# A change to a kernel

A Trainium2 kernel in raw Bass. Each change is traced through the code before it is run; then its result is given, and at the end why.

## The inputs

From the reference program:

~~~python
D_MODEL = 1024
BATCH = 1
SEQ = 512
DEPTH = 2
CONV_WIDTH = 3
A_WIDTH = D_MODEL // 2
A_HEADS = 8
B_WIDTH = D_MODEL // 2
POOL_WINDOWS = (2, 4, 8, 16)
N_POOL_GROUPS = len(POOL_WINDOWS)
POOL_GROUP = B_WIDTH // N_POOL_GROUPS
EVEN_IN = 3 * A_WIDTH + B_WIDTH
HEAD_DIM = 64
N_HEADS = D_MODEL // HEAD_DIM
DILATED_PAIRS = ((128, 1), (512, 4), (2048, 16))
N_REL_BUCKETS = 32
REL_MAX_DISTANCE = 2048
D_FF = 2816
EPS = 1e-6
MASK_VALUE = -1e30
N_EVEN = (DEPTH + 1) // 2
N_ODD = DEPTH // 2
kernel_name = "hybrid_conv_pool_dilated_attn_trunk"
_drawn_inputs = setup_inputs
def setup_inputs(seed: int = 0) -> dict:
    key = jax.random.key(seed)
    ks = jax.random.split(key, 20)
    f32 = jnp.float32
    def nrm(k, shape, scale):
        return jax.random.normal(k, shape, f32) * scale
    return {
        "x": nrm(ks[0], (BATCH, SEQ, D_MODEL), 1.0),
        "rel_bias": nrm(ks[1], (N_REL_BUCKETS, N_HEADS), 0.5),
        "even_norm": 1.0 + nrm(ks[2], (N_EVEN, D_MODEL), 0.02),
        "even_w_in": nrm(ks[3], (N_EVEN, D_MODEL, EVEN_IN), D_MODEL ** -0.5),
        "even_conv_w": nrm(ks[4], (N_EVEN, CONV_WIDTH, A_WIDTH), CONV_WIDTH ** -0.5),
        "even_pool_w": nrm(ks[5], (N_EVEN, N_POOL_GROUPS, POOL_GROUP, POOL_GROUP), POOL_GROUP ** -0.5),
        "even_pool_scale": 1.0 + nrm(ks[6], (N_EVEN, B_WIDTH), 0.02),
        "even_w_out": nrm(ks[7], (N_EVEN, D_MODEL, D_MODEL), D_MODEL ** -0.5),
        "odd_norm": 1.0 + nrm(ks[8], (N_ODD, D_MODEL), 0.02),
        "odd_w_qkv": nrm(ks[9], (N_ODD, D_MODEL, 3 * D_MODEL), D_MODEL ** -0.5),
        "odd_q_norm": 1.0 + nrm(ks[10], (N_ODD, HEAD_DIM), 0.02),
        "odd_k_norm": 1.0 + nrm(ks[11], (N_ODD, HEAD_DIM), 0.02),
        "odd_w_o": nrm(ks[12], (N_ODD, D_MODEL, D_MODEL), D_MODEL ** -0.5),
        "ffn_norm": 1.0 + nrm(ks[13], (DEPTH, D_MODEL), 0.02),
        "ffn_w_up": nrm(ks[14], (DEPTH, D_MODEL, 2 * D_FF), D_MODEL ** -0.5),
        "ffn_conv_w": nrm(ks[15], (DEPTH, CONV_WIDTH, 2 * D_FF), CONV_WIDTH ** -0.5),
        "ffn_conv_b": nrm(ks[16], (DEPTH, 2 * D_FF), 0.02),
        "ffn_w_down": nrm(ks[17], (DEPTH, D_FF, D_MODEL), D_FF ** -0.5),
    }
def setup_inputs(seed=0):
    import zlib
    import numpy as np
    out = dict(_drawn_inputs(seed))
    spreads = {}
    factors = {'even_pool_scale': 5.192,
     'odd_norm': 8.0,
     'odd_q_norm': 8.0,
     'odd_k_norm': 8.0,
     'ffn_norm': 3.309,
     'ffn_conv_b': 3.44}
    for name, (base, spread) in spreads.items():
        noise = np.random.default_rng([zlib.crc32(name.encode()), seed]).standard_normal(out[name].shape)
        drawn = base * np.exp(spread * noise) if base else spread * noise
        out[name] = __import__('jax').numpy.asarray(drawn.astype(out[name].dtype))
    for name, factor in factors.items():
        out[name] = (out[name] * factor).astype(out[name].dtype)
    return out
~~~

## The kernel

This version passes the check below. Parts that the changes do not touch are left out, as marked.

~~~python
from contextlib import ExitStack
import math
import numpy as np
import concourse.bass as bass
from concourse import mybir
F32 = mybir.dt.float32
F32R = mybir.dt.float32r
I32 = mybir.dt.int32
ALU = mybir.AluOpType
ACT = mybir.ActivationFunctionType
P = 128
SEQ = 512
D = 1024
KT = D // P
TB = SEQ // P
D_FF = 2816
FT = D_FF // P
A_WIDTH = D // 2
GROUPS = A_WIDTH // P
POOL_WINDOWS = (2, 4, 8, 16)
PAD = max(POOL_WINDOWS)
TAPS = 3
HEAD = 64
PAIRS = D // (2 * HEAD)
LAST = PAIRS - 1
DILATED = ((128, 1), (512, 4), (2048, 16))
BUCKETS = 32
REL_MAX = 2048
EPS = 1e-6
MASKED = -1e30
NVEC = SEQ + 2 * P
RING = 4
SLOT = KT * P
DOWN_SPLIT = (6, 6, 5, 5)
assert sum(DOWN_SPLIT) == FT
FULL = (SLOT,) * RING
DOWN = tuple(n * P for n in DOWN_SPLIT)
QKV = (6 * P,) * RING
U_IN = 0
U_OUT = U_IN + 4 * GROUPS
U_UP0 = U_OUT + KT
U_DOWN0 = U_UP0 + 2 * FT
U_QKV = U_DOWN0 + 4 * KT
U_WO = U_QKV + 4 * PAIRS
U_UP1 = U_WO + KT
U_DOWN1 = U_UP1 + 2 * FT
UNITS = U_DOWN1 + 4 * KT
assert all(u % RING == 0 for u in (U_OUT, U_UP0, U_DOWN0, U_QKV, U_WO, U_UP1, U_DOWN1, UNITS))
C_GAIN = 0
C_QK = C_GAIN + 4 * KT
C_CONVA = C_QK + 2
C_PSCALE = C_CONVA + TAPS * GROUPS
C_FFN = C_PSCALE + GROUPS
C_ONE = C_FFN + 2 * FT * 8
C_HEAD = C_ONE + 1
C_INV = C_HEAD + 2
C_IDENT = C_INV + GROUPS * PAD
NPAR = C_IDENT + P
MIX = 0
POOLED = 8
POOLW = 12
QT = 8
KTILE = 12
KREST = ((8, 9), (14, 15))
VT = 10
PT = 16
VW = 4 * HEAD
SCORES = sum(P * (b + 1) for b in range(TB))
PACK = [(3, 0, 512), (2, 512, 384), (0, 896, 128), (1, 1024, 256)]
MAGIC = float(0x5F3759DF)
WARM = 5
# ... lines 72 to 86 left out
RUNS = bucket_runs()
# ... lines 88 to 96 left out
class Steps:
    def __init__(self, eng, sem):
        self.eng, self.sem, self.n = eng, sem, 0
    def link(self, instruction):
        self.n += 1
        instruction.then_inc(self.sem, 1)
        self.eng.wait_ge(self.sem, self.n)
def trunk(nc, xt, params, onehot, count, rel, poolw, w_in, w_out, w_up, w_down, w_qkv, w_o, out):
    bias_rows = nc.dram_tensor("bias_rows", [2 * PAIRS, NVEC], F32, kind="Internal").ap()
    with ExitStack() as ctx:
        def sb(name, shape, dt=F32):
            return ctx.enter_context(nc.sbuf_tensor(name, shape, dt))
        def sem(name):
            return ctx.enter_context(nc.semaphore(name))
        x = sb("x", [P, KT, SEQ])
        xh = sb("xh", [P, KT, SEQ], F32R)
        xl = sb("xl", [P, KT, SEQ], F32R)
        bh = sb("bh", [P, FT, SEQ], F32R)
        bl = sb("bl", [P, FT, SEQ], F32R)
        raw = [sb(f"raw{s}", [P, SLOT]) for s in range(RING)]
        wh = [sb(f"wh{s}", [P, SLOT], F32R) for s in range(RING)]
        wl = [sb(f"wl{s}", [P, SLOT], F32R) for s in range(RING)]
        kept_h = sb("kept_h", [P, 2, P], F32R)
        kept_l = sb("kept_l", [P, 2, P], F32R)
        par = sb("par", [P, NPAR])
        rstd = sb("rstd", [P, SEQ])
        ones = sb("ones", [P, P], F32R)
        acc = sb("acc", [P, SEQ])
        sq = sb("sq", [P, SEQ])
        small = sb("small", [P, 5, 16])
        guess = sb("guess", [P, 16], I32)
        epsv = sb("epsv", [P, TB])
        gqs = sb("gqs", [P, 1])
        work = sb("work", [P, 6200])
        def tiles(sizes):
            at, views = 0, []
            for n in sizes:
                views.append(work[:, at:at + n])
                at += n
            assert at <= 6200
            return views
        front = [SEQ, SEQ + 2, SEQ, SEQ, SEQ + PAD, SEQ + PAD, SEQ, SEQ, GROUPS * P]
        hs, zc, cv, ya, pin, pa, pooled, cs, poolraw, pb = tiles(front + [SEQ + PAD])
# ... lines 140 to 146 left out
        bv_sb = sb("bv_sb", [P, NVEC])
# ... lines 148 to 154 left out
        bank = [ctx.enter_context(nc.psum_tensor(f"bank{b}", [P, SEQ], F32)) for b in range(4)]
        spt = ctx.enter_context(nc.psum_tensor("spt", [P, 3 * SEQ], F32))
        obank = ctx.enter_context(nc.psum_tensor("obank", [P, SEQ], F32))
        rbank = [spt[:, 0:SEQ], spt[:, SEQ:2 * SEQ]]
        nbank = spt[:, 2 * SEQ:3 * SEQ]
# ... lines 160 to 172 left out
        s_raw = [sem(f"s_raw{s}") for s in range(RING)]
# ... lines 174 to 177 left out
        s_hi = sem("s_hi")
        s_lo = sem("s_lo")
        s_unit = sem("s_unit")
        s_x = sem("s_x")
# ... lines 182 to 236 left out
        s_ptl = sem("s_ptl")
        s_pv = sem("s_pv")
        s_oh = sem("s_oh")
        s_of = sem("s_of")
        s_ol = sem("s_ol")
        s_kept = sem("s_kept")
        s_wo0 = sem("s_wo0")
        s_store = sem("s_store")
        s_last = [sem("s_last_left"), sem("s_last_right")]
        sides = [slice(0, SEQ // 2), slice(SEQ // 2, SEQ)]
        def col(c):
            return par[:, bass.ds(c, 1)] if not isinstance(c, int) else par[:, c:c + 1]
        def tile(buf, k):
            if isinstance(k, int):
                return buf[:, k, :]
            return buf[:, bass.ds(k, 1), :].rearrange("p a t -> p (a t)")
        def plain(ap):
            return ap.bitcast(F32)
        ident = par[:, C_IDENT:C_IDENT + P]
        def chunk(buf, kk):
            return buf[:].rearrange("p (j k n) -> p j k n", j=4, k=2)[:, :, kk, :]
        def half(h):
            return slice(h * HEAD, (h + 1) * HEAD)
        def spread(view, dims):
            return bass.AP(tensor=view.tensor, offset=view.offset, ap=[view.ap[0]] + dims)
        bhf = bh[:, :, :].rearrange("p a t -> p (a t)")
        blf = bl[:, :, :].rearrange("p a t -> p (a t)")
        def v_tile(pair):
            n = pair % 3
            at = VT * SEQ + n * TB * VW if n < 2 else PT * SEQ + SCORES
            return blf[:, at:at + TB * VW]
        def v_heads(pair, t, lo):
            start, step = t * VW + (HEAD if lo else 0), HEAD if lo else 3 * HEAD
            return spread(v_tile(pair)[:, start:start + 1], [[step, 2], [1, HEAD]])
        def heads_of(buf, which):
            return spread(buf[:, which * P:which * P + 1], [[2 * P, TB], [HEAD, 2], [1, HEAD]])
        def factors(row, which):
            c = 2 * which
            return spread(small[:, row, c:c + 1], [[4, TB], [1, 2], [0, HEAD]])
        def v_part(b):
            return bank[b][:, 2 * P:3 * P].rearrange("q (h c) -> q h c", h=2)
        def token_bank(pair, t):
            return t if pair == 0 else t % 2
        def token_done(eng, pair, t):
            if t < TB - 1:
                eng.wait_ge(s_tok, pair * (TB - 1) + t + 1)
            else:
                eng.wait_ge(s_unit, U_QKV + pair * 4 + 4)
        assert VT * SEQ + 2 * TB * VW <= KREST[1][0] * SEQ and PT * SEQ + SCORES + TB * VW <= FT * SEQ
        assert QT + 4 <= KTILE and KTILE + 4 <= PT
        assert all(MIX + PAIRS <= k < VT or VT + TB <= k < PT for pair in KREST for k in pair)
        pth = bhf[:, PT * SEQ:PT * SEQ + SCORES]
        ptl = blf[:, PT * SEQ:PT * SEQ + SCORES]
        block = ctx.enter_context(nc.Block())
        @block.sync
        def _(sp):
            def load(u, s, dst, src, first=False):
                if not first:
                    sp.wait_ge(s_lo, u - RING + 1)
                sp.dma_start(dst, src).then_inc(s_raw[s], 16)
            def pick(w, i):
                return w[bass.ds(i, 1)].rearrange("a p n -> (a p) n")
            def x_load(k):
                sp.dma_start(x[:, k, :], xt[:, k, :]).then_inc(s_xin[k], 16)
            def first_rows(k0, k1):
                return w_in[0:4, :, k0 * P:k1 * P].rearrange("j p n -> p j n")
            def half_load(u, kk, done):
                sp.dma_start(chunk(raw[u], kk), first_rows(2 * u + kk, 2 * u + kk + 1)).then_inc(done, 16)
            def pair_load(u):
                dst = raw[u][:].rearrange("p (j n) -> p j n", j=4)
                sp.dma_start(dst, first_rows(2 * u, 2 * u + 2)).then_inc(s_raw[u], 16)
            for u in range(2):
                x_load(2 * u)
# ... lines 310 to 317 left out
            x_load(7)
            sp.dma_start(par[:, C_FFN:], params[:, C_FFN:]).then_inc(s_par_b, 16)
            sp.dma_start(poolraw, poolw).then_inc(s_pool, 16)
            for u in range(2):
                sp.wait_ge(s_lo_a[u], 1)
            with sp.Fori(1, GROUPS) as i:
                for s in range(RING):
                    load(U_IN + i * 4 + s, s, raw[s][:], pick(w_in, i * 4 + s))
            def residual_loads(base, w):
                with sp.Fori(0, KT // RING) as i:
                    for s in range(RING):
                        load(base + i * 4 + s, s, raw[s][:], pick(w, i * 4 + s))
            def ffn_loads(layer, up, down):
                with sp.Fori(0, FT // 2) as i:
                    for s in range(RING):
                        load(up + i * 4 + s, s, raw[s][:], pick(w_up, i * 4 + (layer * 2 * FT + s)))
                with sp.Fori(0, KT) as i:
                    at = 0
                    for s, n in enumerate(DOWN_SPLIT):
                        load(down + i * 4 + s, s, raw[s][:, 0:n * P],
                             pick(w_down[:, :, at * P:(at + n) * P], i + layer * KT))
                        at += n
            residual_loads(U_OUT, w_out)
            sp.dma_start(bv_sb[0:2 * PAIRS, :], count).then_inc(s_setup, 16)
            sp.dma_start(rel_t[0:2 * PAIRS, :], rel.rearrange("b h -> h b"),
                         allow_slow_non_contiguous=True).then_inc(s_setup, 16)
            ffn_loads(0, U_UP0, U_DOWN0)
            with sp.Fori(0, PAIRS) as i:
                pair = w_qkv[bass.ds(i, 1)].rearrange("a p (w n) -> (a p) w n", w=3)
                for s in range(RING):
                    load(U_QKV + i * 4 + s, s, raw[s][:, 0:6 * P].rearrange("p (w n) -> p w n", w=3),
                         pair[:, :, 2 * s * P:(2 * s + 2) * P])
            residual_loads(U_WO, w_o)
            ffn_loads(1, U_UP1, U_DOWN1)
            for n in range(KT - 1):
                sp.wait_ge(s_x, 3 * KT + n + 1)
                sp.dma_start(out[n], x[:, n, :]).then_inc(s_store, 16)
            for n, side in enumerate(sides):
                sp.wait_ge(s_last[n], 1)
                sp.dma_start(out[KT - 1][:, side], x[:, KT - 1, side]).then_inc(s_store, 16)
            sp.wait_ge(s_store, 16 * (KT + 1))
        @block.gpsimd
        def _(pool):
            def rest(u, s, n=SLOT):
                pool.wait_ge(s_hi, u + 1)
                nc.gpsimd.tensor_tensor(wl[s][:, 0:n], raw[s][:, 0:n], plain(wh[s][:, 0:n]),
                                        ALU.subtract).then_inc(s_lo, 1)
            def rests(first, end, sizes):
                with pool.Fori(0, (end - first) // RING) as i:
                    for s in range(RING):
                        rest(i * RING + (first + s), s, sizes[s])
            def rest_first(u, kk):
                return nc.gpsimd.tensor_tensor(chunk(wl[u], kk), chunk(raw[u], kk), plain(chunk(wh[u], kk)),
                                               ALU.subtract)
            pool.wait_ge(s_hi, 1)
            rest_first(0, 1).then_inc(s_lo, 1)
            pool.wait_ge(s_hi_a[1], 1)
            rest_first(1, 0).then_inc(s_lo_a[1], 1)
            pool.wait_ge(s_hi, 2)
            rest_first(1, 1).then_inc(s_lo, 1)
            for s in range(2, RING):
                rest(s, s)
            rests(RING, U_DOWN0, FULL)
            rests(U_DOWN0, U_QKV, DOWN)
            rests(U_QKV, U_WO, QKV)
            rests(U_WO, U_DOWN1, FULL)
            rests(U_DOWN1, UNITS, DOWN)
        @block.scalar
        def _(act):
            def round_unit(q, s, first=False, n=SLOT):
                act.wait_ge(s_raw[s], (q + 1) * 16)
                if not first:
                    act.wait_ge(s_unit, q * RING + (s - RING + 1))
                nc.scalar.activation(wh[s][:, 0:n], raw[s][:, 0:n], ACT.Copy).then_inc(s_hi, 1)
            def ahead(base, i, j, sizes=FULL):
                s = (j + 3) % RING
                round_unit(base // RING + i + (j + 3) // RING, s, n=sizes[s])
            def round_first(k):
                act.wait_ge(s_xin[k], 16)
                nc.scalar.activation(xh[:, k, :], x[:, k, :], ACT.Copy, scale=col(C_GAIN + k)).then_inc(s_xh, 1)
            def square_first(k):
                if k >= len(sq_first):
                    act.wait_ge(s_acc, k - len(sq_first) + 2)
                nc.scalar.activation(sq_first[k % len(sq_first)], x[:, k, :], ACT.Square).then_inc(s_sq, 1)
            def prep(norm, k):
                act.wait_ge(s_x, k + ((norm - 1) * KT + 1))
                act.wait_ge(s_acc, k + (norm * (KT + 1) + 1))
                nc.scalar.activation(tile(xh, k), tile(x, k), ACT.Copy,
                                     scale=col(k + (C_GAIN + norm * KT))).then_inc(s_xh, 1)
                nc.scalar.activation(sq[:], tile(x, k), ACT.Square).then_inc(s_sq, 1)
            def keep_rstd(spreads):
                act.wait_ge(s_bc, spreads)
                nc.scalar.activation(rstd[:], nbank, ACT.Copy).then_inc(s_rstd, 1)
            act.dma_start(par[:, 0:C_FFN], params[:, 0:C_FFN]).then_inc(s_par, 16)
            act.wait_ge(s_small, 1)
            nc.scalar.activation(spare[:], gate[:], ACT.Copy)
            def round_chunk(u, kk):
                return nc.scalar.activation(chunk(wh[u], kk), chunk(raw[u], kk), ACT.Copy)
# ... lines 416 to 472 left out
            def residual(norm, base):
                steps = range(KT) if norm == 1 else (None, 3, 4, None, None, 5, 6, 7)
                for n, m in enumerate(steps):
                    if m is not None:
                        ahead(base, m // RING, m % RING)
                    if n:
                        prep(norm, n - 1)
                prep(norm, KT - 1)
                act.wait_ge(s_acc, (norm + 1) * (KT + 1))
                nc.scalar.activation(acc_h, acc[:], ACT.Copy).then_inc(s_acc_h, 1)
            def ffn(layer, up, down):
                def hidden(i, j, first=False, early=False):
                    f = i * 2 + (layer * FT + j)
                    c = C_FFN + layer * FT * 8 + j * 8
                    if first:
                        for n in range(3):
                            ahead(up, 0, n)
                    elif not early:
                        ahead(up, i, 2 * j)
                    act.wait_ge(s_z, f * 2 + 1)
                    if not first:
                        act.wait_ge(s_silu, f)
                    nc.scalar.activation(ug, zg[j][:, 2:], ACT.Identity, bias=col(i * 16 + (c + 3)),
                                         scale=col(i * 16 + (c + 2))).then_inc(s_id, 1)
                    if not first:
                        ahead(up, i, 2 * j + 1)
                    act.wait_ge(s_z, f * 2 + 2)
                    nc.scalar.activation(uu[j], zu[j][:, 2:], ACT.Identity, bias=col(i * 16 + (c + 7)),
                                         scale=col(i * 16 + (c + 6))).then_inc(s_id, 1)
                    if not first:
                        act.wait_ge(s_h, f)
                        nc.scalar.activation(tile(bh, i * 2 + (j - 1)), hf, ACT.Copy).then_inc(s_hh, 1)
                    act.wait_ge(s_t0, f * 2 + 1)
                    nc.scalar.activation(sg, ug, ACT.Silu).then_inc(s_silu, 1)
                hidden(0, 0, True)
                hidden(0, 1, early=True)
                with act.Fori(1, FT // 2) as i:
                    hidden(i, 0)
                    hidden(i, 1)
                ahead(down, 0, 0, DOWN)
                act.wait_ge(s_h, (layer + 1) * FT)
                nc.scalar.activation(bh[:, FT - 1, :], hf, ACT.Copy).then_inc(s_hh, 1)
                for s in range(1, RING):
                    ahead(down, 0, s, DOWN)
                if layer == 0:
                    act.wait_ge(s_bv, len(RUNS) + 1)
                    act.dma_start(bias_rows, bv_sb[0:2 * PAIRS, :]).then_inc(s_rows, 16)
                with act.Fori(1, KT - 1) as n:
                    ahead(down, n, 0, DOWN)
                    if layer == 0:
                        prep(2, n - 1)
                    for s in range(1, RING):
                        ahead(down, n, s, DOWN)
                ahead(down, KT - 1, 0, DOWN)
                if layer == 0:
                    prep(2, KT - 2)
                    for s in range(1, RING):
                        ahead(down, KT - 1, s, QKV)
                    prep(2, KT - 1)
            residual(1, U_OUT)
            ffn(0, U_UP0, U_DOWN0)
            def round_weights(pair, s):
                first = U_QKV + pair * RING
                round_unit(first // RING, s, n=QKV[s] if pair < PAIRS else SLOT)
            def evacuate(pair, t):
                b = token_bank(pair, t)
                token_done(act, pair, t)
                if pair >= 2:
                    act.wait_ge(s_qt, pair - 1)
                    act.wait_ge(s_kt, pair - 1)
                at = slice(t * 2 * P, (t + 1) * 2 * P)
                nc.scalar.activation(qk[pair % 2][:, at], bank[b][:, 0:2 * P], ACT.Copy).then_inc(s_qc, 1)
                if pair:
                    act.wait_ge(s_kn, pair)
                nc.scalar.activation(qksq[:, at], bank[b][:, 0:2 * P], ACT.Square).then_inc(s_qs, 1)
                if pair >= 3:
                    act.wait_ge(s_pv, 2 * (pair - 3) + 2)
# ... lines 550 to 553 left out
            def round_q(pair, h):
                act.wait_ge(s_qt, pair + 1)
                nc.scalar.activation(bh[half(h), QT + 2 * (pair % 2) + h, :], qbank[half(h), :],
                                     ACT.Copy, scale=gqs[half(h), :]).then_inc(s_qh, 1)
            def round_k(pair, h):
                act.wait_ge(s_kt, pair + 1)
                nc.scalar.activation(bh[half(h), KTILE + 2 * (pair % 2) + h, :], kbank[half(h), :],
                                     ACT.Copy, scale=par[half(h), C_QK + 1:C_QK + 2]).then_inc(s_kh, 1)
            def copy_k(pair, h):
                act.wait_ge(s_kt, pair + 1)
# ... lines 564 to 672 left out
        def _(dve):
# ... lines 674 to 689 left out
            def clear_acc():
                nc.vector.memset(acc[:], 0.0).then_inc(s_acc, 1)
            def prep(norm, k):
                rest_x(norm, k)
                add_squares(norm, k, sq[:])
# ... lines 695 to 702 left out
            def norm_rsqrt(norm):
                dve.wait_ge(s_ms, norm + 1)
                link(nc.vector.tensor_scalar(small[:, 0, 0:TB], nbank[:, 0:TB], EPS, None, ALU.add))
                if norm == 2:
                    link(nc.vector.tensor_scalar(epsv[:], small[:, 0, 0:TB], EPS, None, ALU.mult))
                rsqrt(TB, lambda t, y: nc.vector.scalar_tensor_tensor(
                    small[:, 3, 0:TB], t, 1.5, y, ALU.add, ALU.mult).then_inc(s_rn, 1))
# ... lines 710 to 807 left out
            def add_residual(n, used, block_bank, done=s_unit):
                dve.wait_ge(done, used)
                nc.vector.tensor_tensor(tile(x, n), block_bank, tile(x, n), ALU.add).then_inc(s_x, 1)
# ... lines 811 to 813 left out
            def residual(phase, base):
                start_norm(phase + 1)
                for n in range(KT):
                    if phase == 2 and n < 2:
                        add_residual(n, n + 1, wo_bank[n], s_wo0)
                    else:
                        add_residual(n, base + n + 1, (wo_bank if phase == 2 else out_bank)[n])
                    if n:
                        prep(phase + 1, n - 1)
                prep(phase + 1, KT - 1)
                rest_of_squares(phase + 1)
                wide_rsqrt(phase + 1)
            def ffn(layer, up, down):
                for buf in zg + zu:
                    link(nc.vector.memset(buf[:, 0:2], 0.0))
                dve.wait_ge(s_rstd, layer + 2)
                def hidden(i, j, first=False):
                    f = i * 2 + (layer * FT + j)
                    c = C_FFN + layer * FT * 8 + j * 8
                    for n, buf in enumerate((zg[j], zu[j])):
                        dve.wait_ge(s_unit, i * 4 + (up + 2 * j + n + 1))
                        nc.vector.tensor_tensor(buf[:, 2:], bank[2 * j + n][:], rstd[:],
                                                ALU.mult).then_inc(s_z, 1)
                    if not first:
                        finish(f, 1 - j)
                    for tap, done, before in ((1, s_t1, s_id), (0, s_t0, s_t1)):
                        for n, (z, u) in enumerate(((zg[j], ug), (zu[j], uu[j]))):
                            dve.wait_ge(before, f * 2 + (n + 1))
                            nc.vector.scalar_tensor_tensor(
                                u, z[:, tap:tap + SEQ], col(i * 16 + (c + 4 * n + tap)), u,
                                ALU.mult, ALU.add).then_inc(done, 1)
                    if not first:
                        rest(f, i * 2 + (j - 1))
                def finish(f, j):
                    dve.wait_ge(s_silu, f)
                    dve.wait_ge(s_t0, f * 2)
                    if not isinstance(f, int) or f > 1:
                        dve.wait_ge(s_hl, f - 1)
                    nc.vector.tensor_tensor(hf, sg, uu[j], ALU.mult).then_inc(s_h, 1)
                def rest(f, k):
                    dve.wait_ge(s_hh, f)
                    nc.vector.tensor_tensor(tile(bl, k), hf, plain(tile(bh, k)), ALU.subtract).then_inc(s_hl, 1)
                hidden(0, 0, True)
                hidden(0, 1)
                with dve.Fori(1, FT // 2) as i:
                    hidden(i, 0)
                    hidden(i, 1)
                finish((layer + 1) * FT, 1)
                rest((layer + 1) * FT, FT - 1)
                if layer == 0:
                    start_norm(2)
                    bias_vectors()
                    add_residual(0, down + 4, rbank[0])
                    add_residual(1, down + 8, rbank[1])
                    prep(2, 0)
                    with dve.Fori(1, KT // 2) as i:
                        for j in range(2):
                            add_residual(i * 2 + j, i * 8 + (down + 4 * j + 4), rbank[j])
                            prep(2, i * 2 + (j - 1))
                    prep(2, KT - 1)
                    norm_rsqrt(2)
                else:
                    with dve.Fori(0, KT // 2 - 1) as i:
                        for j in range(2):
                            add_residual(i * 2 + j, i * 8 + (down + 4 * j + 4), rbank[j])
                    add_residual(KT - 2, UNITS - 4, rbank[0])
                    dve.wait_ge(s_unit, UNITS)
                    for n, side in enumerate(sides):
                        nc.vector.tensor_tensor(x[:, KT - 1, side], rbank[1][:, side], x[:, KT - 1, side],
                                                ALU.add).then_inc(s_last[n], 1)
            residual(0, U_OUT)
            ffn(0, U_UP0, U_DOWN0)
            def scores(pair, h):
                head = 2 * pair + h
                dve.wait_ge(s_t[h], (pair + 1) * 16)
                dve.wait_ge(s_s, head + 1)
                nc.vector.memset(gate[:], 0.0)
                for b, at, w in PACK:
                    u = w - 1
                    nc.vector.tensor_tensor_reduce(
                        sc[:, at:at + w], spt[:, at:at + w], toep[h][:, u::-1], -1.0, 3e38, ALU.add, ALU.min,
                        nmax[:, b:b + 1]).then_inc(s_neg, 1)
# ... lines 896 to 902 left out
            def rest_pt(head):
                for n, (at, end) in enumerate(((0, SEQ), (SEQ, SCORES))):
                    dve.wait_ge(s_pth, head * 2 + (n + 1))
                    nc.vector.tensor_tensor(ptl[:, at:end], spt[:, at:end], plain(pth[:, at:end]),
                                            ALU.subtract).then_inc(s_ptl, 1)
            def sums(pair, n):
                dve.wait_ge(s_qs, pair * TB + 2 * n + 2)
# ... lines 910 to 1028 left out
        def _(pe):
            mm = nc.tensor.matmul
            def product(dst, s, at, hi, lo, first, last):
                w = slice(at * P, (at + 1) * P)
                mm(dst, wh[s][:, w], hi, start=first, stop=False)
                mm(dst, wh[s][:, w], lo, start=False, stop=False)
                return mm(dst, wl[s][:, w], hi, start=False, stop=last)
            def unit_ready(u):
                pe.wait_ge(s_lo, u + 1)
# ... lines 1038 to 1142 left out
            for n in range(2, KT):
                if n >= 4:
                    pe.wait_ge(s_x, n - 3)
                project(out_bank[n], U_OUT + n, n % RING, bh, bl, MIX)
            def up_part(j, k0, k1):
                for k in range(k0, k1):
                    last = product(bank[j][:], j, k, xh[:, k, :], xl[:, k, :], k == 0, k == KT - 1)
                return last
            def ffn(layer, up, down):
                norm = 2 * layer + 1
                late = layer == 1
                first_two(norm, up, late)
                if late:
                    unit_ready(up + 2)
                    wide_stats(norm)
                    up_part(2, 0, KT).then_inc(s_unit, 1)
                else:
                    project(bank[2][:], up + 2, 2)
                project(bank[3][:], up + 3, 3)
                with pe.Fori(1, FT // 2) as i:
                    for j in range(4):
                        pe.wait_ge(s_z, i * 4 + (layer * 2 * FT + j - 3))
                        project(bank[j][:], i * 4 + (up + j), j)
                def down_block(i, j, first=False):
                    k = 0
                    for s, count_ in enumerate(DOWN_SPLIT):
                        unit_ready(i * 8 + (down + 4 * j + s))
                        if first:
                            pe.wait_ge(s_hl, layer * FT + k + count_)
                        for at in range(count_):
                            last = product(rbank[j], s, at, bh[:, k, :], bl[:, k, :], k == 0, k == FT - 1)
                            k += 1
                        last.then_inc(s_unit, 1)
                down_block(0, 0, True)
                down_block(0, 1)
                with pe.Fori(1, KT // 2) as i:
                    for j in range(2):
                        pe.wait_ge(s_x, i * 2 + (norm * KT + j - 1))
                        down_block(i, j)
            ffn(0, U_UP0, U_DOWN0)
            def pair_weights(buf, k):
                return buf[k // 2][:, 0:6 * P].rearrange("p (w n) -> p w n", w=3)[:, :, (k % 2) * P:(k % 2 + 1) * P]
            def token_product(b, t, k):
                dst = bank[b][:, 0:3 * P].rearrange("q (w n) -> q w n", w=3)
                rows = slice(t * P, (t + 1) * P)
                mm(dst, xh[:, k, rows], pair_weights(wh, k), start=k == 0, stop=False)
                mm(dst, xh[:, k, rows], pair_weights(wl, k), start=False, stop=False)
                return mm(dst, xl[:, k, rows], pair_weights(wh, k), start=False, stop=k == KT - 1)
            def bank_free(pair, t):
                if pair == 1 and t < 2:
                    pe.wait_ge(s_vl, t + 1)
                elif pair:
                    pe.wait_ge(s_vl, pair * TB + t - 1)
            def tokens(pair, n, k0, k1):
                for k in range(k0, k1):
                    if n == 0 and k % 2 == 0:
# ... lines 1199 to 1203 left out
                    if n and k % 2:
                        last.then_inc(s_unit, 1)
            def tokens_end(pair, n):
                if n == 0:
# ... lines 1208 to 1382 left out
def column_tiles(w):
    k, n = w.shape
    return w.reshape(k // P, P, n // P, P).transpose(2, 1, 0, 3).reshape(n // P, P, k)
# ... lines 1386 to 1403 left out
def build(nc, shapes):
    ins = [nc.dram_tensor(name, shape, F32, kind="ExternalInput").ap() for name, shape in shapes.items()]
    out = nc.dram_tensor("out_t", [KT, P, SEQ], F32, kind="ExternalOutput").ap()
    trunk(nc, *ins, out)
# ... lines 1408 to 1428 left out
        "w_down": np.concatenate([column_tiles(w) for w in a(ffn_w_down)]),
# ... lines 1430 to 1439 left out
~~~

## The check

Each version is built for the chip and then run in the instruction-level simulator with its race detector on. The run must end, and the outputs must be finite and agree with the reference within bounds. A version can fail by a data race, a semaphore race, a deadlock, NaN or inf, wrong values, a read of memory that it has not written, or a refusal by the build. The simulator fills memory that was never written with NaN and refuses most reads of bytes that still belong to an earlier tile.

## Change 1, to the kernel above

~~~diff
--- before.py
+++ after.py
@@ -44,8 +44,16 @@
 U_WO = U_QKV + 4 * PAIRS
 U_UP1 = U_WO + KT
 U_DOWN1 = U_UP1 + 2 * FT
-UNITS = U_DOWN1 + 4 * KT
-assert all(u % RING == 0 for u in (U_OUT, U_UP0, U_DOWN0, U_QKV, U_WO, U_UP1, U_DOWN1, UNITS))
+U_FORM = U_DOWN1 + 8
+assert all(u % RING == 0 for u in (U_OUT, U_UP0, U_DOWN0, U_QKV, U_WO, U_UP1, U_DOWN1, U_FORM))
+HALVED = 7
+FORMS = ("a", "b", "acd", "ac", "cd", "upper", "abcd", "d", "lower")
+FORM = {name: n for n, name in enumerate(FORMS)}
+UNITS = U_FORM + (PAIRED := KT // 2 - 1) * len(FORMS)
+SIDE = SEQ // 2
+T3, N2, N1, T4 = range(4)
+T_SIZE = 4 * SEQ
+T_GROUPS = ((0, 1), (2, 3), (4, 5), (6,))
 C_GAIN = 0
 C_QK = C_GAIN + 4 * KT
 C_CONVA = C_QK + 2
@@ -111,8 +119,8 @@
         x = sb("x", [P, KT, SEQ])
         xh = sb("xh", [P, KT, SEQ], F32R)
         xl = sb("xl", [P, KT, SEQ], F32R)
-        bh = sb("bh", [P, FT, SEQ], F32R)
-        bl = sb("bl", [P, FT, SEQ], F32R)
+        both_parts = sb("both_parts", [P, 2, FT, SEQ], F32R)
+        bh, bl = both_parts[:, 0, :, :], both_parts[:, 1, :, :]
         raw = [sb(f"raw{s}", [P, SLOT]) for s in range(RING)]
         wh = [sb(f"wh{s}", [P, SLOT], F32R) for s in range(RING)]
         wl = [sb(f"wl{s}", [P, SLOT], F32R) for s in range(RING)]
@@ -121,13 +129,15 @@
         par = sb("par", [P, NPAR])
         rstd = sb("rstd", [P, SEQ])
         ones = sb("ones", [P, P], F32R)
-        acc = sb("acc", [P, SEQ])
-        sq = sb("sq", [P, SEQ])
+        acc_sq = sb("acc_sq", [P, 2 * SEQ])
+        acc, sq = acc_sq[:, 0:SEQ], acc_sq[:, SEQ:2 * SEQ]
         small = sb("small", [P, 5, 16])
         guess = sb("guess", [P, 16], I32)
         epsv = sb("epsv", [P, TB])
         gqs = sb("gqs", [P, 1])
-        work = sb("work", [P, 6200])
+        with nc.sbuf_tensor("work", [P, 6200], F32) as work:
+            pass
+        t_rest = sb("t_rest", [P, 6200], F32R)
         def tiles(sizes):
             at, views = 0, []
             for n in sizes:
@@ -243,6 +253,13 @@
         s_wo0 = sem("s_wo0")
         s_store = sem("s_store")
         s_last = [sem("s_last_left"), sem("s_last_right")]
+        s_traw = sem("s_traw")
+        s_thi = sem("s_thi")
+        s_tlo = sem("s_tlo")
+        s_v = sem("s_v")
+        s_kept_sum = sem("s_kept_sum")
+        s_joined = sem("s_joined")
+        s_upper = sem("s_upper")
         sides = [slice(0, SEQ // 2), slice(SEQ // 2, SEQ)]
         def col(c):
             return par[:, bass.ds(c, 1)] if not isinstance(c, int) else par[:, c:c + 1]
@@ -287,6 +304,50 @@
         assert all(MIX + PAIRS <= k < VT or VT + TB <= k < PT for pair in KREST for k in pair)
         pth = bhf[:, PT * SEQ:PT * SEQ + SCORES]
         ptl = blf[:, PT * SEQ:PT * SEQ + SCORES]
+        xhf = plain(xh[:]).rearrange("p a t -> p (a t)")
+        xlf = plain(xl[:]).rearrange("p a t -> p (a t)")
+        def t_place(i):
+            buf = (xhf, xlf, plain(t_rest[:]))[min(i // 2, 2)]
+            return buf, (i - 2 * min(i // 2, 2)) * T_SIZE
+        def t_part(group, form, lo):
+            buf, at = t_place(group[0])
+            at += form * SEQ + lo * SIDE
+            return spread(buf[:, at:at + 1], [[T_SIZE, len(group)], [1, SIDE]])
+        def h_part(group, lower, right, lo):
+            k = group[0] + HALVED * lower
+            return (bh, bl)[lo][:, k:k + len(group), right * SIDE:(right + 1) * SIDE]
+        def t_sums(b, group):
+            return spread(b[:, 0:1], [[SIDE, len(group)], [1, SIDE]])
+        def t_values(group):
+            h21 = acc_sq[:, 0:SEQ] if len(group) == 2 else bv_sb[:, SEQ:SEQ + SIDE]
+            return [t_sums(b, group) for b in (bv_sb, h21, rstd)]
+        def form_unit(pair, name):
+            return U_FORM + (pair - 1) * len(FORMS) + FORM[name]
+        def raw_slots():
+            loads = [U_FORM // RING] * RING
+            slots, found = (0, 1, 2, 3), {}
+            for pair in range(1, PAIRED + 1):
+                a, b, c, d = slots
+                for name, s in (("a", a), ("b", b), ("c", c), ("d", d), ("lower", a), ("upper", c)):
+                    loads[s] += 1
+                    found[pair, name] = (s, 16 * loads[s])
+                slots = (c, b, d, a)
+            return found
+        raw_place = raw_slots()
+        cd_sum = acc_sq[:, 0:HALVED * P]
+        kept_up, kept_left = rstd, bv_sb[:, 0:SEQ]
+        chain_bank, right_bank, lower_bank = bank[0], bank[1], bank[2]
+        plain_bank = rbank
+        t_bank = (bank[3][:], nbank, obank[:])
+        def form_source(pair, name):
+            if name == "cd":
+                return cd_sum
+            piece = {"acd": "a", "ac": "c", "abcd": "b"}.get(name, name)
+            n = SLOT if name in ("upper", "lower") else HALVED * P
+            return raw[raw_place[pair, piece][0]][:, 0:n]
+        SUMS = {"cd": 1, "ac": 2, "acd": 3, "abcd": 4}
+        def sum_ready(pair, name):
+            return 4 * (pair - 1) + SUMS[name]
         block = ctx.enter_context(nc.Block())
         @block.sync
         def _(sp):
@@ -331,7 +392,7 @@
                 with sp.Fori(0, FT // 2) as i:
                     for s in range(RING):
                         load(up + i * 4 + s, s, raw[s][:], pick(w_up, i * 4 + (layer * 2 * FT + s)))
-                with sp.Fori(0, KT) as i:
+                with sp.Fori(0, KT if layer == 0 else 2) as i:
                     at = 0
                     for s, n in enumerate(DOWN_SPLIT):
                         load(down + i * 4 + s, s, raw[s][:, 0:n * P],
@@ -349,9 +410,34 @@
                          pair[:, :, 2 * s * P:(2 * s + 2) * P])
             residual_loads(U_WO, w_o)
             ffn_loads(1, U_UP1, U_DOWN1)
-            for n in range(KT - 1):
+            def piece_load(pair, name):
+                n = 2 * pair + (name in ("c", "d", "lower"))
+                k0, k1 = {"a": (0, HALVED), "b": (HALVED, 2 * HALVED), "c": (0, HALVED), "d": (HALVED, 2 * HALVED),
+                          "upper": (2 * HALVED, FT), "lower": (2 * HALVED, FT)}[name]
+                s, _ = raw_place[pair, name]
+                sp.dma_start(raw[s][:, 0:(k1 - k0) * P],
+                             w_down[KT + n][:, k0 * P:k1 * P]).then_inc(s_raw[s], 16)
+            def store(n):
                 sp.wait_ge(s_x, 3 * KT + n + 1)
                 sp.dma_start(out[n], x[:, n, :]).then_inc(s_store, 16)
+            def rest_made(pair, name):
+                sp.wait_ge(s_lo, form_unit(pair, name) + 1)
+            for s, name in enumerate("abcd"):
+                sp.wait_ge(s_lo, U_DOWN1 + RING + s + 1)
+                piece_load(1, name)
+            for pair in range(1, PAIRED + 1):
+                rest_made(pair, "acd")
+                sp.wait_ge(s_v, sum_ready(pair, "abcd"))
+                piece_load(pair, "lower")
+                rest_made(pair, "ac")
+                piece_load(pair, "upper")
+                store(2 * pair - 2)
+                store(2 * pair - 1)
+                if pair < PAIRED:
+                    for name, before in (("a", "upper"), ("b", "abcd"), ("c", "d"), ("d", "lower")):
+                        rest_made(pair, before)
+                        piece_load(pair + 1, name)
+            store(KT - 2)
             for n, side in enumerate(sides):
                 sp.wait_ge(s_last[n], 1)
                 sp.dma_start(out[KT - 1][:, side], x[:, KT - 1, side]).then_inc(s_store, 16)
@@ -381,7 +467,14 @@
             rests(U_DOWN0, U_QKV, DOWN)
             rests(U_QKV, U_WO, QKV)
             rests(U_WO, U_DOWN1, FULL)
-            rests(U_DOWN1, UNITS, DOWN)
+            rests(U_DOWN1, U_FORM, DOWN)
+            for pair in range(1, PAIRED + 1):
+                for name in FORMS:
+                    u, src = form_unit(pair, name), form_source(pair, name)
+                    n = src.shape[1]
+                    pool.wait_ge(s_hi, u + 1)
+                    nc.gpsimd.tensor_tensor(wl[u % RING][:, 0:n], src, plain(wh[u % RING][:, 0:n]),
+                                            ALU.subtract).then_inc(s_lo, 1)
         @block.scalar
         def _(act):
             def round_unit(q, s, first=False, n=SLOT):
@@ -512,6 +605,9 @@
                 ahead(down, 0, 0, DOWN)
                 act.wait_ge(s_h, (layer + 1) * FT)
                 nc.scalar.activation(bh[:, FT - 1, :], hf, ACT.Copy).then_inc(s_hh, 1)
+                if layer == 1:
+                    last_down()
+                    return
                 for s in range(1, RING):
                     ahead(down, 0, s, DOWN)
                 if layer == 0:
@@ -529,6 +625,58 @@
                     for s in range(1, RING):
                         ahead(down, KT - 1, s, QKV)
                     prep(2, KT - 1)
+            def round_form(pair, name):
+                u, src = form_unit(pair, name), form_source(pair, name)
+                n = src.shape[1]
+                if name in SUMS:
+                    act.wait_ge(s_v, sum_ready(pair, name))
+                else:
+                    s, landed = raw_place[pair, name]
+                    act.wait_ge(s_raw[s], landed)
+                act.wait_ge(s_unit, u - RING + 1)
+                nc.scalar.activation(wh[u % RING][:, 0:n], src, ACT.Copy).then_inc(s_hi, 1)
+            def round_t(g):
+                group = T_GROUPS[g]
+                for form, made, src in ((T3, 1, t_values(group)[2]), (N1, 3, t_sums(t_bank[1], group)),
+                                        (N2, 4, t_sums(t_bank[2], group)), (T4, 4, t_sums(t_bank[0], group))):
+                    act.wait_ge(s_traw, 4 * g + made)
+                    nc.scalar.activation(t_part(group, form, 0).bitcast(F32R), src, ACT.Copy).then_inc(s_thi, 1)
+            def keep_sum(pair, name, dst):
+                act.wait_ge(s_unit, form_unit(pair, name) + 1)
+                nc.scalar.activation(dst, chain_bank[:], ACT.Copy).then_inc(s_kept_sum, 1)
+            def last_down():
+                ahead(U_DOWN1, 0, 1, DOWN)
+                round_t(0)
+                ahead(U_DOWN1, 0, 2, DOWN)
+                ahead(U_DOWN1, 0, 3, DOWN)
+                round_t(1)
+                ahead(U_DOWN1, 1, 0, DOWN)
+                round_form(1, "a")
+                round_t(2)
+                round_form(1, "b")
+                round_t(3)
+                round_form(1, "acd")
+                for pair in range(1, PAIRED + 1):
+                    round_form(pair, "ac")
+                    if pair > 1:
+                        act.wait_ge(s_x, 3 * KT + 2 * pair - 1)
+                    else:
+                        act.wait_ge(s_tlo, 4 * len(T_GROUPS))
+                    keep_sum(pair, "a", kept_up[:])
+                    round_form(pair, "cd")
+                    if pair > 1:
+                        act.wait_ge(s_x, 3 * KT + 2 * pair)
+                    keep_sum(pair, "acd", kept_left)
+                    round_form(pair, "upper")
+                    round_form(pair, "abcd")
+                    round_form(pair, "d")
+                    act.wait_ge(s_upper, pair)
+                    keep_sum(pair, "cd", kept_up[:])
+                    round_form(pair, "lower")
+                    if pair < PAIRED:
+                        round_form(pair + 1, "a")
+                        round_form(pair + 1, "b")
+                        round_form(pair + 1, "acd")
             residual(1, U_OUT)
             ffn(0, U_UP0, U_DOWN0)
             def round_weights(pair, s):
@@ -873,14 +1021,109 @@
                     prep(2, KT - 1)
                     norm_rsqrt(2)
                 else:
-                    with dve.Fori(0, KT // 2 - 1) as i:
-                        for j in range(2):
-                            add_residual(i * 2 + j, i * 8 + (down + 4 * j + 4), rbank[j])
-                    add_residual(KT - 2, UNITS - 4, rbank[0])
-                    dve.wait_ge(s_unit, UNITS)
+                    last_down()
+            def t_forms(g):
+                group = T_GROUPS[g]
+                def value(dst, lower, right):
+                    return nc.vector.tensor_tensor(dst, plain(h_part(group, lower, right, 0)),
+                                                   plain(h_part(group, lower, right, 1)), ALU.add)
+                h12, h21, t3 = t_values(group)
+                h22 = t4 = t_sums(t_bank[0], group)
+                h11 = n1 = t_sums(t_bank[1], group)
+                n2 = t_sums(t_bank[2], group)
+                link(value(h12, 0, 1))
+                link(value(h22, 1, 1))
+                nc.vector.tensor_tensor(t3, h22, h12, ALU.subtract).then_inc(s_traw, 1)
+                link(value(h11, 0, 0))
+                dve.wait_ge(s_traw, 4 * g + 1)
+                nc.vector.scalar_tensor_tensor(n2, t3, -1.0, h11, ALU.mult, ALU.subtract).then_inc(s_traw, 1)
+                nc.vector.tensor_tensor(n1, h11, h12, ALU.subtract).then_inc(s_traw, 1)
+                link(value(h21, 1, 0))
+                dve.wait_ge(s_traw, 4 * g + 3)
+                nc.vector.scalar_tensor_tensor(t4, n2, -1.0, h21, ALU.mult, ALU.subtract).then_inc(s_traw, 1)
+                for n, (form, src) in enumerate(((T3, t3), (N1, n1), (N2, n2), (T4, t4))):
+                    dve.wait_ge(s_thi, 4 * g + n + 1)
+                    nc.vector.tensor_tensor(t_part(group, form, 1).bitcast(F32R), src, t_part(group, form, 0),
+                                            ALU.subtract).then_inc(s_tlo, 1)
+            def weight_sum(pair, name):
+                def piece(which):
+                    return form_source(pair, {"a": "a", "b": "b", "c": "ac", "d": "d"}[which])
+                if name == "cd":
+                    for which in "cd":
+                        s, landed = raw_place[pair, which]
+                        dve.wait_ge(s_raw[s], landed)
+                    if pair > 1:
+                        dve.wait_ge(s_lo, form_unit(pair - 1, "cd") + 1)
+                    dst, one, two = cd_sum, piece("c"), piece("d")
+                elif name == "ac":
+                    s, landed = raw_place[pair, "a"]
+                    dve.wait_ge(s_raw[s], landed)
+                    dve.wait_ge(s_v, sum_ready(pair, "cd"))
+                    dst, one, two = piece("c"), piece("a"), piece("c")
+                elif name == "acd":
+                    dve.wait_ge(s_lo, form_unit(pair, "a") + 1)
+                    dve.wait_ge(s_v, sum_ready(pair, "ac"))
+                    dst, one, two = piece("a"), cd_sum, piece("a")
+                else:
+                    dve.wait_ge(s_lo, form_unit(pair, "b") + 1)
+                    dve.wait_ge(s_v, sum_ready(pair, "acd"))
+                    dst, one, two = piece("b"), piece("a"), piece("b")
+                nc.vector.tensor_tensor(dst, one, two, ALU.add).then_inc(s_v, 1)
+            def fold(n, side, pieces, op):
+                dst = x[:, n, side]
+                link(nc.vector.tensor_tensor(dst, dst, pieces[0], op))
+                return nc.vector.tensor_tensor(dst, dst, pieces[1], op)
+            def done(pair, name):
+                dve.wait_ge(s_unit, form_unit(pair, name) + 1)
+            def joined(pair, n, kept, b):
+                dve.wait_ge(s_kept_sum, 3 * (pair - 1) + n)
+                nc.vector.tensor_tensor(kept, b[:], kept, ALU.add).then_inc(s_joined, 1)
+            def halves(buf):
+                return buf[:, 0:SIDE], buf[:, SIDE:SEQ]
+            def last_pair(pair):
+                upper, lower = 2 * pair, 2 * pair + 1
+                left, right = sides
+                done(pair, "b")
+                joined(pair, 1, kept_up[:], right_bank)
+                dve.wait_ge(s_joined, 3 * pair - 2)
+                fold(upper, left, halves(kept_up), ALU.add).then_inc(s_upper, 1)
+                done(pair, "cd")
+                joined(pair, 3, kept_up[:], lower_bank)
+                dve.wait_ge(s_joined, 3 * pair - 1)
+                link(fold(lower, right, halves(kept_up), ALU.subtract))
+                done(pair, "upper")
+                dve.wait_ge(s_upper, pair)
+                link(nc.vector.tensor_tensor(x[:, upper, :], plain_bank[0], x[:, upper, :], ALU.add))
+                done(pair, "abcd")
+                fold(upper, right, halves(chain_bank), ALU.add).then_inc(s_x, 1)
+                if pair < PAIRED:
+                    for name in ("cd", "ac", "acd"):
+                        weight_sum(pair + 1, name)
+                done(pair, "d")
+                joined(pair, 2, kept_left, lower_bank)
+                dve.wait_ge(s_joined, 3 * pair)
+                link(fold(lower, left, halves(kept_left), ALU.subtract))
+                if pair < PAIRED:
+                    weight_sum(pair + 1, "abcd")
+                done(pair, "lower")
+                if pair < PAIRED:
+                    nc.vector.tensor_tensor(x[:, lower, :], plain_bank[1], x[:, lower, :], ALU.add).then_inc(s_x, 1)
+                else:
                     for n, side in enumerate(sides):
-                        nc.vector.tensor_tensor(x[:, KT - 1, side], rbank[1][:, side], x[:, KT - 1, side],
+                        nc.vector.tensor_tensor(x[:, lower, side], plain_bank[1][:, side], x[:, lower, side],
                                                 ALU.add).then_inc(s_last[n], 1)
+            def last_down():
+                t_forms(0)
+                t_forms(1)
+                add_residual(0, U_DOWN1 + 4, rbank[0])
+                t_forms(2)
+                for name in ("cd", "ac", "acd"):
+                    weight_sum(1, name)
+                t_forms(3)
+                weight_sum(1, "abcd")
+                add_residual(1, U_DOWN1 + 8, rbank[1])
+                for pair in range(1, PAIRED + 1):
+                    last_pair(pair)
             residual(0, U_OUT)
             ffn(0, U_UP0, U_DOWN0)
             def scores(pair, h):
@@ -1175,10 +1418,64 @@
                         last.then_inc(s_unit, 1)
                 down_block(0, 0, True)
                 down_block(0, 1)
+                if layer == 1:
+                    for pair in range(1, PAIRED + 1):
+                        last_pair(pair)
+                    return
                 with pe.Fori(1, KT // 2) as i:
                     for j in range(2):
                         pe.wait_ge(s_x, i * 2 + (norm * KT + j - 1))
                         down_block(i, j)
+            def halved(pair, name, b, parts, start):
+                u = form_unit(pair, name)
+                s = u % RING
+                unit_ready(u)
+                wide = b[:].rearrange("p (w n) -> p w n", w=2)
+                for i in range(HALVED):
+                    w = slice(i * P, (i + 1) * P)
+                    moving = parts(i)
+                    mm(wide, wh[s][:, w], moving, start=start and i == 0, stop=False,
+                       skip_group_check=True)
+                    last = mm(b[:, 0:SIDE], wl[s][:, w], moving[:, 0, :], start=False, stop=i == HALVED - 1,
+                              skip_group_check=True)
+                last.then_inc(s_unit, 1)
+            def hidden_parts(lower, right):
+                return lambda i: both_parts[:, :, i + HALVED * lower, right * SIDE:(right + 1) * SIDE]
+            def t_parts(form):
+                def parts(i):
+                    buf, at = t_place(i)
+                    return buf[:, at + form * SEQ:at + (form + 1) * SEQ].bitcast(F32R).rearrange(
+                        "p (w n) -> p w n", w=2)
+                return parts
+            def plain_tiles(pair, name, b):
+                u = form_unit(pair, name)
+                unit_ready(u)
+                for at, k in enumerate(range(2 * HALVED, FT)):
+                    last = product(b, u % RING, at, bh[:, k, :], bl[:, k, :], at == 0, k == FT - 1)
+                last.then_inc(s_unit, 1)
+            def last_pair(pair):
+                before = 3 * (pair - 1)
+                tiles = 3 * KT + 2 * pair
+                if pair > 1:
+                    pe.wait_ge(s_x, tiles - 1)
+                halved(pair, "a", chain_bank, hidden_parts(0, 0), True)
+                halved(pair, "b", right_bank, hidden_parts(1, 0), True)
+                pe.wait_ge(s_kept_sum, before + 1)
+                pe.wait_ge(s_tlo, 4 * len(T_GROUPS))
+                halved(pair, "acd", chain_bank, t_parts(N2), False)
+                if pair > 1:
+                    pe.wait_ge(s_joined, before)
+                halved(pair, "ac", lower_bank, t_parts(T3), True)
+                pe.wait_ge(s_kept_sum, before + 2)
+                halved(pair, "cd", chain_bank, t_parts(N1), False)
+                pe.wait_ge(s_x, tiles - 1)
+                plain_tiles(pair, "upper", plain_bank[0])
+                pe.wait_ge(s_kept_sum, before + 3)
+                halved(pair, "abcd", chain_bank, hidden_parts(1, 1), False)
+                pe.wait_ge(s_joined, before + 2)
+                halved(pair, "d", lower_bank, t_parts(T4), False)
+                pe.wait_ge(s_x, tiles)
+                plain_tiles(pair, "lower", plain_bank[1])
             ffn(0, U_UP0, U_DOWN0)
             def pair_weights(buf, k):
                 return buf[k // 2][:, 0:6 * P].rearrange("p (w n) -> p w n", w=3)[:, :, (k % 2) * P:(k % 2 + 1) * P]
~~~

### Trace

1. Hunks in order.
   - Constants: `U_FORM = U_DOWN1 + 8`, nine forms for each of `PAIRED` = 8//2-1 = 3 pairs, so `UNITS = U_FORM + 27`.
   - Buffers: `bh`/`bl` become views of `both_parts`, `acc`/`sq` views of `acc_sq`. `work` is released at once and `t_rest` (F32R, same size) follows it.
   - Seven new semaphores, plus helpers for transformed activations (`t_*`), weight pieces (`raw_slots`) and banks.
   - SP loads pieces a, b, c, d, lower, upper; Pool makes rests of forms; Act rounds forms and T values and keeps partial sums.
   - DVE builds T values and weight sums and folds results; PE runs seven halved products plus two plain ones per pair.

2. Algebra first. From `t_forms`: T3 = h22-h12, N1 = h11-h12, N2 = -T3-h11 = h12-h22-h11, T4 = -N2-h21 = h22+h11-h12-h21.
   - Upper left: a·h11 + b·h21.
   - Upper right is the chain a·h11 + (a+c+d)N2 + (c+d)N1 + (a+b+c+d)h22. The a terms leave a·h12, the c and d terms cancel, b·h22 remains. Correct.
   - Lower right: the chain after `cd` plus (a+c)T3 gives -c·h12-d·h22, and it is folded with `ALU.subtract`. Correct.
   - Lower left: the chain after `acd` plus (a+c)T3 + d·T4 gives -c·h11-d·h21, subtracted. Correct.
   - Hidden tiles 0–6 and 7–13 are halved; 14–21 are eight plain tiles, 8·128 = 1024 = `SLOT`.

3. Unit order and ring. PE order is a, b, acd, ac, cd, upper, abcd, d, lower, which equals `FORMS`; Act and Pool use the same order. `ahead(U_DOWN1,1,0)` rounds unit U_DOWN1+7, so form a (unit U_FORM) is next. `act.wait_ge(s_unit, u - RING + 1)` means unit u-4 is consumed before its `wh` slot is rewritten. Pool writes `wl` only after `s_hi`. Closed.

4. Raw slots. Pair 1: a0, b1, c2, d3, lower into 0, upper into 2. Pair 2: (2,1,3,0). Pair 3: (3,1,0,2). The loads for pair+1 wait for upper (slot of the new a), abcd (b), d (c) and lower (d). `lower` waits for the rest of `acd` and for `s_v` of `abcd`, the last reader of raw a. Each slot starts at `U_FORM // RING` loads, matching `(q + 1) * 16`. In-place sums: `acd` over a waits for `s_lo` of form a; `abcd` over b waits for `s_lo` of b; `cd_sum` for the next pair waits for the rest of `cd`. No stale piece can be read.

5. Memory for T values. Tiles 0,1 lie in `xh` (2·2048 = 4096 elements), 2,3 in `xl`, 4–6 in `t_rest` up to 6144 of 6200. Are old readers gone? The up products ended before the last z multiplications; DVE issues `t_forms` after `rest((layer + 1) * FT, FT - 1)`, which waits for Act's reading of `hf`. The links in `t_forms` follow that read on DVE, and Act writes `t_rest` only after `s_traw` 9. `h21` occupies acc_sq for groups 0–2; `cd_sum` overwrites it after `t_forms(2)`, whose T4 rounding wait proves the sum used. Group 3 takes `bv_sb[:, SEQ:SEQ + SIDE]`, clear of that. Written before read throughout.

6. PSUM. The T values use bank3, nbank and obank; the down blocks use spt's first two banks. Act reads N1 at count 4g+3, when DVE is making T4 from obank into bank3; Act reads obank and bank3 at 4g+4. DVE's rest of each form waits for `s_thi`, so it is one bank behind Act. VectorE may take only one PSUM tensor input, as the Trainium skill states: t3, n2, n1 and t4 each have one.

7. Chain banks. Act copies bank0 after `a` while PE writes bank1 for `b`; PE waits `before + 1` before `acd`, `before + 2` before `cd`, `before + 3` before `abcd`. Bank2: `d` waits `s_joined >= before + 2`, that is, joins 1 and 3; next pair's `ac` waits for all three. Plain bank 0 waits `s_x >= tiles - 1`, plain bank 1 `tiles`: pair 1 needs 3KT+1 and 3KT+2 from `add_residual`, pair 2 3KT+3 and 3KT+4. Bank0 of pair 2 waits for 3KT+3, after `abcd` was folded. Starts: only the first matmul of `a`, `b` and `ac` has `start`, clearing the whole bank's bits; later groups add. This agrees with the `first_mm` rule in the Trainium skill.

8. Kept sums. `kept_up` is `rstd`: pair 1 overwrites it after `s_tlo` 16; `cd`'s copy waits for `s_upper`; pair 2 waits for `s_x` 3KT+3, after the lower-right fold was linked. `kept_left` waits for 3KT+4. Joins issue as 1, 3, 2, giving 3p-2, 3p-1, 3p as waited.

9. Deadlock?
   - Pair 1: DVE's `acd` needs the rest of form a; Act rounds a before `round_t(2)`. `abcd` needs the rest of b, rounded before `round_t(3)`, which DVE supplies first. No cycle.
   - Pair 1 to 2: DVE's `cd` of pair 2 waits for piece d, which waits for the rest of `lower`. Act reaches `lower` after keeping `cd`, which needs `s_upper`, already given. DVE's `acd` of pair 2 needs form a, needing only `upper` consumed. Form `acd` needs `d` consumed, and PE's `d` needs just two joins. No cycle.
   - Pair 3: nothing is prefetched. SP stores 0–5 in the loop, 6 at `s_x` 3KT+7, then two halves: nine stores, `16 * (KT + 1)`.

10. Same-engine hazards on DVE. `n2` reads `h11` in nbank; the next instruction writes `n1` over nbank with no wait for `s_traw` 4g+2. Could the write overtake the read? `n2` has consumed its input before its pipe empties, and the Trainium skill says that the next op does not start until the pipe is empty; its warning concerns read-after-write. All read-after-writes here are waited, among others through `link`, `s_traw`, `s_joined`, `s_v`, `s_upper`, and the link within `fold`. Elsewhere the code does wait for its own earlier reads (`ac` waits for `cd`), so a stricter detector would find this spot first; the skill does not say how the detector counts it. A residual doubt, not a demonstrated failure.

11. Legality. `wide` is 2×256 = 512 fp32, one bank; the moving pair from `both_parts` has the same shape. T values are written as F32R by Act and DVE. Left-out lines use `acc`, `bh` and views of `work`; how they slice them is not printed.

12. Forecast: counts, slots, banks and algebra all agree. The riskiest access is `n1` written in place over nbank right after `n2` read it; VectorE's in-order issue behind a pipe flush closes it. Other risky reuse, `kept_up` over `rstd`, is closed by `act.wait_ge(s_tlo, 4 * len(T_GROUPS))`. A pass is the likelier result, with a data race at `n1` as the chief alternative.

Verdict before the run: it passes the check (chance of passing: 68 in 100).

### Result

The version passed the check. It also gave the right result on a Trainium2 chip.

## Why change 1 passed

A near version failed with a data race:

~~~text
PsumBankConflict: PSUM bank conflict (core 0): PE WRITE(bank2) and the earlier DVE READ(bank2) both use PSUM bank 2, partitions 0-31, and nothing orders them: the earlier instruction is DVE instruction #1141 and engine PE is only synchronized with DVE instructions through #1140.
Prior Instruction I-3992 : DVE TensorTensor wait:S[s_kept_sum]>=2 out=[dt.float32@bv_sb_set:[[768, 128], [1, 512]]] in=[dt.float32@bank2_set:[[512, 128], [1, 512]], dt.float32@bv_sb_set:[[768, 128], [1, 512]]] op=AluOpType.add  update:S[s_joined]++1
[cut]
~~~

From that version to this one:

~~~diff
--- before.py
+++ after.py
@@ -1464,4 +1464,6 @@
                 pe.wait_ge(s_tlo, 4 * len(T_GROUPS))
                 halved(pair, "acd", chain_bank, t_parts(N2), False)
+                if pair > 1:
+                    pe.wait_ge(s_joined, before)
                 halved(pair, "ac", lower_bank, t_parts(T3), True)
                 pe.wait_ge(s_kept_sum, before + 2)
~~~

The tightest reuse is bank2 across pairs. The last reader in pair p is `joined(pair, 2, kept_left, lower_bank)` on VectorE. The next pair's `ac` starts afresh in that bank on TensorE. Two added lines order them: `if pair > 1:` and `pe.wait_ge(s_joined, before)`. For pair 2 `before` is 3, and join 2 of pair 1 is the third join, so the bank has been read.

No other PE wait before that `ac` reaches that join. `pe.wait_ge(s_x, tiles - 1)`, 3KT+3 for pair 2, is met by the `abcd` fold, which DVE issues earlier. The rests for pair 2's `acd` and `ac` rest on `weight_sum(pair + 1, name)`, also issued before `done(pair, "d")`.

The near version lacked just these lines. Its message names a DVE read of bank2 with `S[s_kept_sum]>=2`: pair 1, n = 2. PE was synchronized through #1140 and the join is #1141; #1140 is likely the `acd` weight sum just before it. The message names only a PE write of bank2; it is likely the next pair's `ac`.

The deciding rule, that two engines on one bank and quadrant must be ordered, stands in the message and in the Trainium skill's page on PSUM.

The trace in hindsight. The forecast was right. Step 7 decided it: "next pair's `ac` waits for all three" is the very line the near version lacked. Step 12 nevertheless named `n1` over nbank as the riskiest access, not this one.

Step 7 is false in "only the first matmul of `a`, `b` and `ac` has `start`": `plain_tiles` passes `at == 0`, so the first matmuls of `upper` and `lower` start too, in their own banks; the conclusion stands.

The doubt in step 10 is settled only as to the result of this build: the detector reported nothing for `n1` written behind the read by `n2`, and the chip's result was right. The reason given in steps 10 and 12 does not hold as stated: the page cited there adds that a next op that is not held starts earlier, and nothing in its model holds `n1` (every operand starts in quadrant 0, and `n2` has no pointer scalar), so the pipe flush is not shown to close this reuse. Step 11 left the uses of `acc`, `bh` and `work` in unprinted lines open; the pass settles those for this build.

To carry over. When a PSUM bank is reused on the next trip of a loop with no drain or barrier between, find its last reader on each engine that reads it, in that engine's issue order, and check that the new writer's wait counts, directly or through another engine's waits, that very read or a later compute instruction of that engine, not just an instruction issued before it.
